# A change to a kernel

A Trainium2 kernel in raw Bass. Each change is traced through the code before it is run; then its result is given, and at the end why.

## The inputs

From the reference program:

~~~python
D_MODEL = 2048
BATCH = 1
SEQ = 256
DEPTH = 2
HEAD_DIM = 128
BLOCK = 128
WINDOW = 128
RMS_EPS = 1e-6
NEG_INF = -1e30
SWA_HEADS = 8
SWA_KV_HEADS = 2
SWA_WIDTH = SWA_HEADS * HEAD_DIM
SWA_KV_WIDTH = SWA_KV_HEADS * HEAD_DIM
MLA_HEADS = 4
MLA_NOPE_DIM = 128
MLA_ROPE_DIM = 64
MLA_V_DIM = 128
MLA_Q_RANK = 384
MLA_KV_RANK = 256
MLA_WIDTH = MLA_HEADS * MLA_V_DIM
ROPE_THETA = 10000.0
DIFF_HEADS = 4
DIFF_QK_DIM = 64
DIFF_V_DIM = 128
DIFF_QK_WIDTH = DIFF_HEADS * 2 * DIFF_QK_DIM
DIFF_WIDTH = DIFF_HEADS * DIFF_V_DIM
D_MIX = SWA_WIDTH + MLA_WIDTH + DIFF_WIDTH
SPLIT_SIZES = (SWA_WIDTH, SWA_KV_WIDTH, SWA_KV_WIDTH, SWA_WIDTH,
               MLA_Q_RANK, MLA_KV_RANK, MLA_ROPE_DIM, MLA_WIDTH,
               DIFF_QK_WIDTH, DIFF_QK_WIDTH, DIFF_WIDTH, DIFF_WIDTH)
SPLIT_OFFSETS = tuple(int(o) for o in np.cumsum(SPLIT_SIZES)[:-1])
D_IN = int(sum(SPLIT_SIZES))
DEPTH_2 = 1
H_A = 8
DH_A = 64
DILATED_PATTERNS = ((128, 1), (512, 4), (2048, 16))
H_C = 8
def setup_inputs(seed=0):
    out = dict(first_inputs(seed))
    for name, value in second_inputs(seed + 1).items():
        if name != "x":
            out[name + "_2"] = value
    return out
def setup_inputs(seed=0):
    import zlib
    import numpy as np
    out = dict(_drawn_inputs(seed))
    spreads = {}
    factors = {'norm_g': 3.264,
     'swa_sink': 59.488,
     'mla_q_norm': 8.0,
     'mla_kv_norm': 8.0,
     'diff_lambda': 3.19,
     'diff_subln': 5.437,
     'norm1_g_2': 7.158,
     'norm2_g_2': 5.288,
     'ada_b_2': 2.746,
     'dn_norm_g_2': 8.0,
     'attn_sinks_2': 49.472,
     'router_group_b_2': 38.617,
     'router_expert_b_2': 36.041,
     'final_norm_g_2': 20.987}
    for name, (base, spread) in spreads.items():
        noise = np.random.default_rng([zlib.crc32(name.encode()), seed]).standard_normal(out[name].shape)
        drawn = base * np.exp(spread * noise) if base else spread * noise
        out[name] = __import__('jax').numpy.asarray(drawn.astype(out[name].dtype))
    for name, factor in factors.items():
        out[name] = (out[name] * factor).astype(out[name].dtype)
    return out
~~~

## The kernel

This version passes the check below. Parts that the changes do not touch are left out, as marked.

~~~python
import math
from contextlib import ExitStack
import numpy as np
import concourse.bass as bass
from concourse import mybir
from concourse.alu_op_type import AluOpType as ALU
P = 128
S = 256
TT = S // P
D = 2048
KB = D // P
LAYERS = 2
U = 512
HALF = 8 * U
RING = 4
AQ, AK, AV, AG, CQ, CKV, KR, BG, DQ, DK, DV, DG, D_IN = 0, 1024, 1280, 1536, 2560, 2944, 3200, 3264, 3776, 4288, 4800, 5312, 5824
REST = D_IN - 11 * U
QR_K, KVR_K = 3, 2
UQ, UKV = 768, 1024
EPS = 1e-6
BIG = 1e32
A2Q, A2K, A2V, BQ, BK, BV, BZ, BB, BA, C2Q, C2K, C2V, N_IN = 0, 512, 1024, 1536, 2048, 2560, 3584, 4608, 4616, 4624, 5136, 5264, 5392
ORDER = (5, 6, 11, 7, 8, 9, 10, 0, 2, 3, 1, 4)
SLOPES8 = [2.0 ** -(i + 1) for i in range(8)]
SLOPES4 = [2.0 ** -(2 * (i + 1)) for i in range(4)]
SC128, SC64, SC192 = 128 ** -0.5, 64 ** -0.5, 192 ** -0.5
MAGIC = 12582912.0
TWO_PI_A = 6.28125
TWO_PI_B = float(np.float32(2 * math.pi - 6.28125))
TWO_PI_C = 2 * math.pi - 6.28125 - TWO_PI_B
G_, QN_, SK_, LP_, SB_, LC_, SMALL = 0, 16, 21, 29, 285, 413, 415
C_ID, C_FREQ, C_SEL, C1 = 0, 128, 160, 161
class Parts:
    pass
class Tally:
    def __init__(self, base=0, first=0):
        self.base, self.n = base, first
    def next(self, by=1):
        self.n += by
        return self.base + self.n
    def now(self):
        return self.base + self.n
PER = dict(hu=0, ta=32, td=18, tdr=18, pja=16, xo=4, s=20, m=20, e=20, c=4, o=16, q=6, rin=6, rout=6, yh=4)
NARROW = ORDER.index(11)
UNITS = 16
PIECES_IN = [4 if s == NARROW else 8 for s in range(UNITS)]
FIRST = [sum(PIECES_IN[:s]) for s in range(UNITS + 1)]
NPC = FIRST[UNITS]
AHEAD = 2
WIDE = 1024
HI_RING = 4
OUT_HALVES = ((0, 1), (1, 1), (0, 0), (1, 0), (2, 1), (2, 0), (3, 1), (3, 0))
UNIT_TASKS = {4: [("mla_rope", 0)], 5: [("soft", "M0"), ("soft", "M1")], 6: [("out", "M0"), ("prep_d", 0)],
              7: [("gates_d", 0), ("out", "M1"), ("soft", "D0"), ("soft", "D1")], 8: [("out", "D0"), ("soft", "D2"), ("out", "D1")],
              9: [("soft", "D3"), ("out", "D2"), ("prep_w", 0)], 10: [("out", "D3"), ("soft", "W0"), ("soft", "W1"), ("out", "W0")],
              11: [("prep_w", 1), ("soft", "W2"), ("out", "W1"), ("y", (5, 4, 7, 6))],
              12: [("soft", "W3"), ("out", "W2"), ("y", (0, 1)), ("out", "W3"), ("y", (2,))], 13: [("y", (3,))]}
# ... lines 58 to 71 stand in the diff
X_AT = {0: (14, 1), 1: (14, 5), 2: (15, 4), 3: (0, 4)}
def steps_of(kind, arg):
    if kind == "out":
        return 2 if arg[0] == "D" else 4
    return {"mla_rope": 6, "prep_d": 4, "prep_w": 2 if arg else 3, "soft": 2, "gates_d": 0, "y": len(arg) if kind == "y" else 0}[kind]
def places():
    at = {}
    for s, tasks in UNIT_TASKS.items():
        keys = [(kind, arg, i) for kind, arg in tasks for i in range(steps_of(kind, arg))]
        assert len(keys) == len(FIXED[s]), s
        at.update((key, FIRST[s] + n) for key, n in zip(keys, FIXED[s]))
    return at
PLACE = places()
def ahead_of(n):
    return min(n + AHEAD, max(n, min(x for x in FIRST if x > n) - 1))
class Halves:
    def __init__(self):
        self.order, self.loaded, self.slot, self.free = [], {}, {}, {}
        count, user = [0] * RING, [None] * RING
        n = 0
        for l in range(LAYERS):
            for s in range(UNITS):
                mine = []
                for j in range(1 if s == NARROW else 2):
                    key = ("w", l, s, j) if s < 12 else ("o", l, 2 * (s - 12) + j)
                    mine.append((key, n % 3, ("piece", l * NPC + FIRST[s] + 4 * j + 4)))
                    n += 1
                for key, slot, done in mine:
# ... lines 100 to 106 stand in the diff
        self.order += late
        for p in range(UNITS2):
            for j in (0, 1):
                self.take(("w2", p, j), (1 - j if p + j else 2), ("piece", Q2 + 8 * p + 4 * j + 4), count, user)
        for h in range(8):
            self.take(("o2", h), h % RING, ("piece", O2 + FREED2[h]), count, user)
    def take(self, key, slot, done, count, user):
        count[slot] += 16
        self.slot[key], self.loaded[key], self.free[key] = slot, count[slot], user[slot]
        user[slot] = done
Q2, UNITS2 = LAYERS * NPC, 11
O2 = Q2 + 8 * UNITS2
PIECES_ALL = O2 + 32
SEEN = ((0, 0), (0, 1), (1, 1))
KROWS2 = (4, 5, 6, 7, 8, 9, 10, 11, 0, 1, 2, 3, 12, 13, 14, 15)
OUT2 = ((0, 0), (1, 0), (0, 1), (1, 1), (2, 0), (2, 1), (3, 0), (3, 1))
PIECES2 = [(h, i) for h in (0, 1) for i in range(4)] + [(2, 0), (2, 1), (2, 2), (3, 0), (3, 1), (2, 3), (3, 2), (3, 3)] + \
    [(h, i) for h in (4, 5, 6, 7) for i in range(4)]
FREED2 = [max(r for r, (h, i) in enumerate(PIECES2) if h == n) + 1 for n in range(8)]
DONE2 = [max(FREED2[h] for h in range(8) if OUT2[h][0] == c) for c in range(4)]
FIRST2 = [min(r for r, (h, i) in enumerate(PIECES2) if OUT2[h][0] == c) for c in range(4)]
TURNS2 = (2, 3, 4, 5, 0, 1, 6, 7)
HALVES = Halves()
def piece(q):
    if q >= O2:
        h, i = PIECES2[q - O2]
        k = 8 * OUT2[h][1] + 2 * i
        return LAYERS, UNITS2 + OUT2[h][0], i, ("o2", h), i * WIDE, KROWS2[k:k + 2], U
    if q >= Q2:
        p, i = divmod(q - Q2, 8)
        width = min(U, N_IN - ORDER2[p] * U)
        return LAYERS, p, i, ("w2", p, i // 4), i % 4 * 2 * width, range(2 * i, 2 * i + 2), width
    l, r = divmod(q, NPC)
    s = max(i for i in range(UNITS) if FIRST[i] <= r)
    i = r - FIRST[s]
    if s == NARROW:
        return l, s, i, ("w", l, s, 0), i * 4 * REST, range(4 * i, 4 * i + 4), REST
    if s < 12:
        return l, s, i, ("w", l, s, i // 4), i % 4 * WIDE, range(2 * i, 2 * i + 2), U
    h = 2 * (s - 12) + i // 4
    k = 8 * OUT_HALVES[h][1] + 2 * (i % 4)
    return l, s, i, ("o", l, h), i % 4 * WIDE, range(k, k + 2), U
CH = 64
K_LEV, K_U, K_NEG, K_ONE = 0, 6 * P, 7 * P, 8 * P
ORDER2 = (9, 4, 3, 5, 6, 0, 1, 10, 7, 8, 2)
EARLY = 4
PIECES = 8
GAPS = [("gates", 0, 0)] + [(kind, t, n) for t in range(TT) for kind, n in
        [("expand", 0), ("gram", 0), ("first", 0)] + [(x, i) for i in range(1, 6) for x in ("x", "grow")] +
        [("apply", 0), ("qdec", 0)] + [(x, c) for c in (0, 1) for x in ("new", "state")]]
LONG_BEHIND = {("expand", 0): 2, ("gram", 0): 2, ("expand", 1): 3, ("gram", 1): 2}
GAPS_AT = [40 + sum(LONG_BEHIND.get(g[:2], 1) for g in GAPS[:k]) for k in range(len(GAPS))]
CONV = (BK, BQ, BV, BV + U)
STEPS2 = [((0, i), "h", i + 3) for i in range(1, 5)] + [((0, 7), "cw", 0), ((1, 1), "gates_in", 0)]
for c, (to, taps, silu, back) in enumerate((((2, 2), ((2, 3), (2, 4), (2, 5), (2, 6)), (2, 7), (3, 2)),
                                            ((3, 3), ((3, 4), (3, 5), (3, 6), (3, 7)), (4, 0), (4, 2)),
                                            ((4, 3), ((4, 4), (4, 5), (4, 6), (4, 7)), (5, 0), (5, 2)),
                                            ((5, 3), ((5, 4), (5, 5), (5, 6), (5, 7)), (6, 1), (6, 3)))):
    STEPS2 += [(to, "to", c), (silu, "silu", c), (back, "back", c)] + [(at, "tap", (c, 3 - n)) for n, at in enumerate(taps)]
STEPS2 += [((4, 3), "norm_in", 0), ((4, 6), "norm", 0)] + [(divmod(at, 8), "delta", g) for at, g in zip(GAPS_AT, GAPS)]
STEPS2 = [sorted((x for x in STEPS2 if x[0][0] == p), key=lambda x: x[0]) for p in range(len(ORDER2))]
COPIED = ("x", "apply", "qdec")
PAIRS2 = [("A", g) for g in range(4)] + [("C", g) for g in range(4)]
def levels_of(m):
    return [m.cb[:, :, :].rearrange("p k n -> p (k n)")[:, i * P:(i + 1) * P] for i in range(4)] + \
           [m.ropeq[:, :, :, :].rearrange("p t h n -> p (t h n)")[:, i * P:(i + 1) * P] for i in range(2)]
def second_buffers(m):
    rq = m.ropeq[:, :, :, :].rearrange("p t h n -> p (t h n)")
    m.level = [x[:, 0:CH] for x in levels_of(m)]
    m.eye = levels_of(m)[0][:, CH:P]
    m.uincl, m.neg = rq[:, 2 * P:3 * P], rq[:, 3 * P:3 * P + CH]
    m.ones = m.ropet[:, :, :, :].rearrange("p t h n -> p (t h n)")[:, 0:P]
    m.rel = {"A": m.dist[:, :, :], "C": m.distm[:, :, :]}
# ... lines 180 to 227 left out
def second_sync(m, sp):
    a, ring = m.a, m.ring
    sp.wait_ge(m.o_used, LAYERS * PER["o"] + 1)
    sp.dma_start(m.fn_late, a["final_norm"][D // 2:D].rearrange("(a n) -> a n", a=1).partition_broadcast(P)).then_inc(m.fn_in, 16)
    w, wo = a["w_in_2"][0], a["w_out_2"][0]
    def half(key, src, width):
        if HALVES.free[key]:
            sp.wait_ge(m.pc_used, HALVES.free[key][1])
        i = HALVES.slot[key]
# ... lines 237 to 242 left out
    for dst, src in ((lev, a["cst2"][:, 0:4 * P]), (rq, a["cst2"][:, 4 * P:8 * P]), (m.ones, a["cst2"][:, 8 * P:9 * P]),
                     (m.dist[:, :, :].rearrange("p t n -> p (t n)"), a["rel_a"]),
                     (m.distm[:, :, :].rearrange("p t n -> p (t n)"), a["rel_c"]), (m.ada_part[:, :], a["cnt_a"]),
# ... lines 246 to 250 left out
    for p, u in enumerate(ORDER2):
        if p == 0:
            continue
# ... lines 254 to 256 left out
    for n in range(8):
# ... lines 258 to 260 left out
        if n == 6:
            sp.wait_ge(m.o_used, LAYERS * PER["o"] + 16 + 1)
# ... lines 263 to 265 left out
def second_gpsimd(nc, m, pool, split_to, x_scaled):
    n = LAYERS * PER["rin"] + 1
# ... lines 268 to 281 left out
def second_tensor(nc, m, pe):
    PROJ, HT, QK, X, Y, bank, ident = m.PROJ, m.HT, m.QK, m.X, m.Y, m.bank, m.ident
    mm = nc.tensor.matmul
    ta, td = Tally(LAYERS * PER["ta"], 1), Tally(LAYERS * PER["td"], 1)
    pjc = LAYERS * PER["pja"]
# ... lines 287 to 520 left out
    s_n, o_n, e_n, y_n = LAYERS * PER["s"], LAYERS * PER["o"], LAYERS * PER["e"], 0
# ... lines 522 to 545 left out
    def out(n):
        nonlocal o_n
        kind, g = PAIRS2[n]
        pe.wait_ge(m.o_used, o_n + 1)
# ... lines 550 to 686 left out
def second_scalar(nc, m, act, ACT, split_to):
    A_ = nc.scalar.activation
    PROJ, bank, X, Y = m.PROJ, m.bank, m.X, m.Y
    ta = Tally(LAYERS * PER["ta"])
# ... lines 691 to 709 left out
    for rows, at in zip(m.g_rows, (2 * D, 5 * D)):
# ... lines 711 to 771 left out
    for p, u in enumerate(ORDER2):
        width = min(U, N_IN - u * U)
        for at, kind, arg in STEPS2[p]:
            if kind in ("gates_in", "silu", "back", "delta"):
                to(*at)
            if kind == "gates_in":
                act.wait_ge(m.pj_copied, LAYERS * PER["pja"] + 1)
# ... lines 779 to 787 left out
            elif kind == "back":
# ... lines 789 to 792 left out
                if arg < 2:
                    act.wait_ge(m.td_copied, LAYERS * PER["td"] + 1 + 5 + arg)
# ... lines 795 to 802 left out
    m_n, y_n = LAYERS * PER["m"], 0
# ... lines 804 to 826 left out
    def evac(n):
        act.wait_ge(m.o_ready, LAYERS * PER["o"] + 2 * n + 2)
        kb = n if n < 4 else n + 8
        A_(m.y_pair2(kb // 2, "hi")[:, kb % 2 * S:kb % 2 * S + S], bank[7][:, 0:S], ACT.Copy).then_inc(m.o_used, 2)
# ... lines 831 to 902 left out
def second_vector(nc, m, dve, AX, steps0):
    V = nc.vector
    PROJ, bank, X, Y, HT = m.PROJ, m.bank, m.X, m.Y, m.HT
    steps = steps0
    td = Tally(LAYERS * PER["tdr"])
    def link(ins):
        nonlocal steps
        steps += 1
        ins.then_inc(m.dve_step, 1)
        dve.wait_ge(m.dve_step, steps)
# ... lines 913 to 915 left out
    rr = LAYERS * PER["rout"]
# ... lines 917 to 931 left out
    for j in range(8):
        if j % 2:
            dve.wait_ge(m.td_ready, td.next())
        else:
            dve.wait_ge(m.ta_ready, LAYERS * PER["ta"] + j // 2 + 1)
# ... lines 937 to 946 left out
    dve.wait_ge(m.ta_copied, LAYERS * PER["ta"] + 1 + 5)
# ... lines 948 to 956 left out
    def delta(kind, t, n):
# ... lines 958 to 989 left out
        for b in (0, 1):
# ... lines 991 to 993 left out
            if kind in COPIED:
                continue
# ... lines 996 to 1070 left out
    for p, u in enumerate(ORDER2):
        for at, kind, arg in STEPS2[p]:
# ... lines 1073 to 1078 left out
            elif kind == "back":
                copy(PROJ[:, 1, CONV[arg]:CONV[arg] + U], m.free_bank(p, 1)[:, :])
                turns += 1
                dve.wait_ge(m.td_copied, LAYERS * PER["td"] + td.n + 1)
                dve.wait_ge(m.ta_copied, LAYERS * PER["ta"] + turns)
# ... lines 1084 to 1089 left out
    dve.wait_ge(m.pj_copied, LAYERS * PER["pja"] + UNITS2 - 1)
# ... lines 1091 to 1099 left out
    s_n, e_n, y_n = LAYERS * PER["s"], LAYERS * PER["e"], 0
# ... lines 1101 to 1107 left out
    def soft(n):
# ... lines 1109 to 1127 left out
    def weights_of(n):
# ... lines 1129 to 1131 left out
        for i in (0, 1):
# ... lines 1133 to 1135 left out
            if kind == "A":
# ... lines 1137 to 1141 left out
                dve.wait_ge(m.c_ready, LAYERS * PER["c"] + h + 1)
# ... lines 1143 to 1155 left out
    def sums_parts(n):
        dve.wait_ge(m.o_used, LAYERS * PER["o"] + 1 + 2 * n + 2)
# ... lines 1158 to 1162 left out
    soft(0)
    copy(HT[:, 6:8, :], bank[7][:, :])
    soft(1)
# ... lines 1166 to 1173 left out
    soft(2)
# ... lines 1175 to 1178 left out
    soft(3)
    sums_parts(1)
    weights_of(3)
    soft(4)
    sums_parts(2)
    weights_of(4)
    soft(5)
    sums_parts(3)
    weights_of(5)
    soft(6)
    sums_parts(4)
    weights_of(6)
    soft(7)
# ... lines 1192 to 1260 left out
def moe_buffers(m):
# ... lines 1262 to 1272 left out
    m.hid = m.dist[:, :, :].rearrange("p t n -> p (t n)")
    m.hs = m.distm[:, :, :].rearrange("p t n -> p (t n)")
# ... lines 1275 to 1289 left out
def moe_sync(m, sp):
# ... lines 1291 to 1303 left out
    for n, src in enumerate(body_loads(0)):
# ... lines 1305 to 1309 left out
        if n == 0:
            sp.wait_ge(m.o_used, LAYERS * PER["o"] + 8 + 1)
        if n == 1:
            sp.wait_ge(m.o_used, LAYERS * PER["o"] + 16 + 1)
# ... lines 1314 to 1316 left out
        if NS <= n < NS + 4:
# ... lines 1318 to 1326 left out
            continue
# ... lines 1328 to 1336 left out
def moe_gpsimd(nc, m, pool):
    def root(n, lo, hi):
        pool.wait_ge(m.rin_ready, LAYERS * PER["rin"] + 3 + n)
# ... lines 1340 to 1482 left out
def moe_scalar(nc, m, act, ACT):
    A_ = nc.scalar.activation
    X, Y, bank = m.X, m.Y, m.bank
    act.wait_ge(m.rms_ready, LAYERS * PER["rout"] + 4)
# ... lines 1487 to 1542 left out
def moe_vector(nc, m, dve, AX, steps0):
    V = nc.vector
    X, Y, bank = m.X, m.Y, m.bank
    steps = steps0
    def link(ins):
        nonlocal steps
        steps += 1
        ins.then_inc(m.dve_step, 1)
        dve.wait_ge(m.dve_step, steps)
    rr = LAYERS * PER["rout"] + 3
# ... lines 1553 to 1696 left out
def program(nc, ctx, a, out):
# ... lines 1698 to 1721 left out
    dist = sb("dist", [P, TT, S])
    distm = sb("dist_masked", [P, TT, S])
# ... lines 1724 to 1760 left out
    in_small, in_pos, half_ready, angles_ready, setup_a, mod_out = (
        sem(n) for n in ("small_in", "pos_in", "half_ready", "angles_ready", "setup_a", "mod_out"))
# ... lines 1763 to 1766 left out
    o_ready, o_used, sq_ready, rin_ready, rms_ready = (
        sem(n) for n in ("o_ready", "y_ready", "squares_ready", "rms_in_ready", "rms_ready"))
    cn_ready, rope_ready, lam_in, lam_ready, cur_ready = (
        sem(n) for n in ("c_normed", "rope_ready", "lam_in", "lam_exp", "small_cur_ready"))
    dve_step = sem("dve_step")
# ... lines 1772 to 1776 left out
    m.X, m.HT, m.PROJ, m.Y, m.QK, m.PB, m.PT, m.dist, m.distm, m.cb = (
        X, HT, PROJ, Y, QK, PB, PT, dist, distm, cb)
# ... lines 1779 to 1785 left out
    m.c_ready, m.o_ready, m.o_used, m.sq_ready, m.rin_ready, m.rms_ready, m.dve_step, m.half_ready = (
        c_ready, o_ready, o_used, sq_ready, rin_ready, rms_ready, dve_step, half_ready)
# ... lines 1788 to 1869 left out
    def weights(q, parts):
        _, _, _, key, at, ks, width = piece(q)
        return (ring_r if parts else ring)[:, HALVES.slot[key], at:at + len(ks) * width]
# ... lines 1873 to 1888 left out
    def _(sp):
        def freed(key):
            if HALVES.free[key]:
                kind, value = HALVES.free[key]
                assert kind == "piece"
                sp.wait_ge(pc_used, value)
        def half(key, src):
            freed(key)
            i = HALVES.slot[key]
# ... lines 1898 to 1910 left out
        for key in HALVES.order:
            kind, l = key[0], key[1]
            if kind == "w":
                _, _, s, j = key
                half(key, a["w_in_rest"][l] if s == NARROW else w_in_d[l, ORDER[s], j])
                if l and s == 0 and j == 1:
                    up_weights(l)
            elif kind == "a":
                h = key[1]
# ... lines 1920 to 1930 left out
            else:
                h = key[2]
                half(key, w_out_d[l, OUT_HALVES[h][0], OUT_HALVES[h][1]])
# ... lines 1934 to 1989 left out
    def _(pe):
# ... lines 1991 to 2015 left out
        def by_hi(q, v, first):
            l, u, i, key, _, ks, width = piece(q)
# ... lines 2018 to 2028 left out
        def by_lo(q, v, end):
            l, u, i, key, _, ks, width = piece(q)
# ... lines 2031 to 2063 left out
        def scores(kind, h, comp):
            pe.wait_ge(s_used, s.now())
            s.next()
            group = "W1" if kind == "W" and h >= 4 else kind
# ... lines 2068 to 2084 left out
        def weighted(value):
            pe.wait_ge(o_used, o.now())
# ... lines 2087 to 2131 left out
        def steps(l, u):
            out, v = [], evacuations(u - 1)
            for kind, arg in UNIT_TASKS.get(u, ()):
# ... lines 2135 to 2141 left out
                elif kind in ("prep_d", "prep_w"):
                    cols = (DQ, DQ + 2 * P, DK, DK + 2 * P) if kind == "prep_d" else ((AQ, AQ + 2 * P, AK), (AQ + 4 * P, AQ + 6 * P))[arg]
                    group = "D" if kind == "prep_d" else ("W", "W1")[arg]
# ... lines 2145 to 2149 left out
                elif kind == "soft":
                    do = [lambda h=h, arg=arg: begin(l, arg, *h) for h in heads(arg)]
                elif kind == "y":
                    of = {0: "W0", 1: "W1", 2: "W2", 3: "W3"}
                    do = [lambda j=j: (pe.wait_ge(o_used, 1 + 16 * l + (8 if j >= 4 else 10 + 2 * j)), y_pairs(l, j)) for j in arg]
                else:
                    for i, (k, h, _) in enumerate(heads(arg)):
# ... lines 2157 to 2160 left out
                        if arg == "M0" and i == 0:
                            do.append(lambda at=at: (pe.wait_ge(ada_used, ADA_FIRST[l][6]), weighted(lambda kt: PROJ[:, kt, at:at + P])))
                            continue
# ... lines 2164 to 2167 left out
        for l in range(LAYERS):
            for u in range(12):
                def bank_free():
                    v = sums(u)
                    if u >= 7:
                        pe.wait_ge(ada_used, ADA_FIRST[l][u])
# ... lines 2174 to 2182 left out
                    mla_norm(l)
                    mla_up(l)
            def out_free(col):
                if col == 0:
                    pe.wait_ge(ada_used, ADA_FIRST[l][12])
                pe.wait_ge(pj_copied, 16 * l + 15 + col) if col < 2 else pe.wait_ge(xo, 1 + 4 * l + col - 1)
            for u in range(12, UNITS):
                later = steps(l, u)
                for n in range(3) if l < LAYERS - 1 else ():
                    if X_AT[n][0] == u:
                        later.append((X_AT[n][1], lambda n=n: x_chunk(l + 1, n)))
                unit(l, u, later, out_free)
        assert ta.n - 1 == LAYERS * PER["ta"] and td.n - 1 == LAYERS * PER["td"], (ta.n, td.n)
        assert s.n - 1 == LAYERS * PER["s"] and e.n == LAYERS * PER["e"] and o.n - 1 == LAYERS * PER["o"] and c.n == LAYERS * PER["c"]
        second_tensor(nc, m, pe)
        moe_tensor(nc, m, pe)
    @block.scalar
    def _(act):
        A_ = nc.scalar.activation
        act.sem_inc(ta_copied, 1)
        act.dma_start(c_rows, a["c_2"][0].rearrange("(b c) -> b c", c=P)).then_inc(c_in, 16)
        act.dma_start(cst[:, :], a["cst1"]).then_inc(in_cst, 16)
        act.dma_start(small_all[:, :], a["small"]).then_inc(in_small, 16)
        act.dma_start(posi[:, :], a["pos_cols"]).then_inc(in_pos, 16)
        act.dma_start(PT[:, :, :, :].rearrange("p a b c -> p (a b c)").bitcast(i32)[:, 0:S],
                      a["positions"].rearrange("(a n) -> a n", a=1).partition_broadcast(P)).then_inc(in_pos, 16)
        act.wait_ge(c_in, 16)
        A_(c_rows, c_rows, ACT.Silu).then_inc(c_ready_, 1)
        act.wait_ge(c_ready_, 1)
        act.dma_start(c_act[0, :].rearrange("(b c) -> b c", c=P), c_rows).then_inc(c_out, 16)
        act.wait_ge(in_small, 16)
        ta, pj, mr, o = Tally(), Tally(), Tally(), Tally()
        split = 0
        def split_to(q):
            nonlocal split
            while split <= min(q, PIECES_ALL - 1):
                _, u, i, key, _, _, _ = piece(split)
                if i % 4 == 0:
                    act.wait_ge(w_in[HALVES.slot[key]], HALVES.loaded[key])
                if split >= HI_RING:
                    act.wait_ge(pc_used, split - HI_RING + 1)
                A_(rounded(split), weights(split, False), ACT.Copy).then_inc(w_hi_ready, 1)
                split += 1
        def copy(dst, src):
            act.wait_ge(ta_ready, ta.next())
            A_(dst, src, ACT.Copy).then_inc(ta_copied, 1)
        def squares(n):
            at = (CQ, AQ, AQ + U, DV)[n]
            for t in range(TT):
                last = A_(PROJ[:, t, at:at + U], X[:, t, n * U:(n + 1) * U], ACT.Square, accum_out=ssx[:, 0, t, n:n + 1])
            if n == 3:
                last.then_inc(sq_ready, 1)
            else:
                last.then_inc(sqx_ready, 1)
        def x_rounded(l, n):
            for j in (2 * n, 2 * n + 1):
                if j % 2 == 0:
                    act.wait_ge(ta_ready, ta.next())
                else:
                    act.wait_ge(td_ready, PER["tdr"] * l + (j + 1) // 2)
                ps = psTD if j % 2 else psTA
                for b in (0, 1):
                    last = A_(HT_r[:, 2 * j + b, :], ps[:, b * S:(b + 1) * S], ACT.Copy, scale=small(l, G_ + 2 * j + b, 1))
                last.then_inc(x_hi_ready, 1)
        def evac(l, v, out, width, silu, scaled):
            for t in range(TT):
                src = bank[2 * (v % 2) + t]
                cuts = [(0, silu[0], ACT.Copy), (silu[0], silu[1], ACT.Silu), (silu[1], width, ACT.Copy)]
                for lo, hi, f in cuts:
                    if hi > lo:
                        last = A_(out(t, lo, hi), src[:, lo:hi], f, **({"scale": rms[:, t:t + 1]} if scaled else {}))
# ... lines 2254 to 2259 stand in the diff
                        (ropeq[:, 0, :, :].rearrange("p h n -> p (h n)") if t else PB[:, 1, 1, :])
                    last = A_(junk, PROJ[:, t, at:at + w], ACT.Square, accum_out=ss[:, 2 + 2 * i + t:3 + 2 * i + t])
            last.then_inc(sq_ready, 1)
        def mla_up(l):
            for n, (lo, hi) in enumerate(((0, 512), (512, 768))):
                act.wait_ge(pj_ready, pj.next())
                evac(l, 3 + n, lambda t, x, y: mlaq[:, t, lo + x:lo + y], hi - lo, (0, 0), False)
            for n in (0, 1):
                act.wait_ge(pj_ready, pj.next())
                evac(l, 5 + n, lambda t, x, y: mlakv[:, t, n * U + x:n * U + y], U, (0, 0), False)
        def task(l, kind, arg):
            to = lambda i: split_to(l * NPC + ahead_of(PLACE[kind, arg, i]))
            if kind == "mla_rope":
                for i, dst in ((0, QK[:, 5:7, :]), (2, QK[:, 9:11, :]), (4, QK[:, 13:15, :])):
                    to(i)
                    copy(dst, psTA[:, :])
            elif kind == "prep_d":
                to(0)
                copy(QK[:, 0:2, :], psTA[:, :])
                to(2)
                act.wait_ge(ta_ready, ta.next())
                for c, r in enumerate(ROWS):
                    last = A_(QK[r, KEYS_D[c]:KEYS_D[c] + 2, :], psTA[r, :], ACT.Copy)
                last.then_inc(ta_copied, 1)
            elif kind == "prep_w":
                for i, dst in ((0, QK[:, 0:2, :]),) if arg else ((0, QK[:, 8:10, :]), (2, QK[:, 12:14, :])):
                    to(i)
                    copy(dst, psTA[:, :])
            elif kind == "soft":
                pbuf, (_, mm, nm, den, es, _) = PBS[buffer_of(arg)], STATS[buffer_of(arg)]
                for i, (k, h, _) in enumerate(heads(arg)):
                    to(i)
                    act.wait_ge(m_ready, mr.next())
                    if k == "W":
                        A_(es[:, i, :], mm[:, i, :], ACT.Exp, bias=small(l, SK_ + h, 1), scale=-1.0)
                    sc = {"M": SC192, "D": SC64, "W": SC128}[k]
                    for t in range(TT):
                        last = A_(pbuf[:, i, t, :], pbuf[:, i, t, :], ACT.Exp, bias=nm[:, i, t:t + 1], scale=sc,
                                  accum_out=den[:, i, t:t + 1])
                    last.then_inc(e_ready, 1)
            elif kind == "out":
                for i in range(1 if arg[0] == "D" else 2):
                    to(2 * i)
                    copy(PT[:, :, :, :], psTA[:, :])
                    n = o.next()
                    if arg[0] == "D":
                        to(1)
                        act.wait_ge(o_ready, n)
                        rec = STATS[buffer_of(arg)][5]
                        for t in range(TT):
                            last = A_(ropeq[:, t, 0:2, :].rearrange("p h n -> p (h n)"), psO[:, t * P:(t + 1) * P], ACT.Square,
                                      scale=rec[:, 0, t:t + 1], accum_out=ss[:, 6 + t:7 + t])
                        last.then_inc(sq_ready, 1)
            elif kind == "y":
                for i, j in enumerate(arg):
                    if j % 2 == 0:
                        to(i)
                        act.wait_ge(ta_ready, ta.next())
                        A_(y_pair(j, "hi"), psTA[:, :], ACT.Copy).then_inc(y_hi_ready, 1)
        def last_squares(n):
            act.wait_ge(xo, 1 + 4 * (LAYERS - 1) + n + 1)
            if n:
                act.wait_ge(m.x_squared, n)
            for t in range(TT):
                last = A_(m.junk1(t, 0), X[:, t, n * U:(n + 1) * U], ACT.Square, accum_out=ssx[:, 0, t, n:n + 1])
            if n == 3:
                act.wait_ge(m.xf_half, 1)
                last = A_(m.junk1(0, 1), m.xf[:, 0, n * U:(n + 1) * U], ACT.Square, accum_out=ssx[:, 1, 0, n:n + 1])
            last.then_inc(m.x_squared, 1)
        def spill(l, n):
            act.wait_ge(xo, 1 + 4 * l + n + 1)
# ... lines 2331 to 2333 left out
        for l in range(LAYERS):
            q = l * NPC
            if l == 0:
# ... lines 2337 to 2343 left out
                act.wait_ge(angles_ready, 1)
                A_(sinT[:, :, :], dist[:, 0, 0:64].rearrange("p (t n) -> p t n", t=TT), ACT.Sin).then_inc(setup_a, 1)
                A_(cosT[:, :, :], dist[:, 1, 0:64].rearrange("p (t n) -> p t n", t=TT), ACT.Sin).then_inc(setup_a, 1)
# ... lines 2347 to 2353 left out
            for p, u in enumerate(ORDER):
                split_to(q + FIRST[p + 1] + AHEAD)
                act.wait_ge(pc_used, q + FIRST[p + 1])
                if p == 0:
                    act.wait_ge(rms_ready, PER["rout"] * l + 1)
# ... lines 2359 to 2393 left out
        assert ta.n == LAYERS * PER["ta"] and mr.n == LAYERS * PER["m"], (ta.n, mr.n)
# ... lines 2395 to 2397 left out
    def _(dve):
        V = nc.vector
        steps = 0
        def link(ins):
            nonlocal steps
            steps += 1
            ins.then_inc(dve_step, 1)
            dve.wait_ge(dve_step, steps)
        dve.sem_inc(td_copied, 1)
        dve.sem_inc(s_used, 1)
        dve.sem_inc(o_used, 1)
# ... lines 2409 to 2412 left out
        def angles():
# ... lines 2414 to 2426 left out
            link(V.tensor_scalar(dist[:, 0, 0:64], ang, -3.1415925, 3.1415925, ALU.max, ALU.min))
# ... lines 2428 to 2430 left out
            V.tensor_scalar(dist[:, 1, 0:64], r_, -3.1415925, 3.1415925, ALU.max, ALU.min).then_inc(angles_ready, 1)
# ... lines 2432 to 2443 left out
        def x_remainder(l, n):
            if l:
                dve.wait_ge(spilled[n], 16 * l)
            if n == 3:
                dve.wait_ge(sq_ready, PER["q"] * l + 1)
# ... lines 2449 to 2494 left out
        def task(l, u, kind, arg):
# ... lines 2496 to 2520 left out
            elif kind == "prep_w":
                copy(QK[:, 2:4, :] if arg else QK[:, 10:12, :], psTD[:, :])
                after(l, u, kind, arg, 0)
            elif kind == "soft":
                pbuf, (mx, mm, nm, _, _, _) = PBS[buffer_of(arg)], STATS[buffer_of(arg)]
                for i, (k, h, _) in enumerate(heads(arg)):
# ... lines 2527 to 2530 left out
                    elif k == "D":
                        ins = V.scalar_tensor_tensor(pb, dist[:, :, :], -SLOPES4[h] / SC64, ps, ALU.mult, ALU.add)
                    else:
                        ins = V.scalar_tensor_tensor(pb, distm[:, :, :], -SLOPES8[h] / SC128, ps, ALU.mult, ALU.add)
                    ins.then_inc(s_used, 1)
                    dve.wait_ge(s_used, s_c.next())
                    link(V.tensor_reduce(mx[:, i, :], pb, AX.X, ALU.max))
                    if k == "W":
                        link(V.tensor_scalar(mm[:, i, :], mx[:, i, :], SC128, small(l, SK_ + h, 1), ALU.mult, ALU.max))
                        last = V.tensor_scalar(nm[:, i, :], mm[:, i, :], -1.0, None, ALU.mult)
                    else:
                        last = V.tensor_scalar(nm[:, i, :], mx[:, i, :], -(SC192 if k == "M" else SC64), None, ALU.mult)
                    last.then_inc(m_ready, 1)
                    after(l, u, kind, arg, i)
            elif kind == "diff":
                pbuf, (_, _, _, den, _, rec) = PBS[buffer_of(arg)], STATS[buffer_of(arg)]
                dve.wait_ge(e_ready, e.next(2))
                link(V.reciprocal(rec[:, :, :], den[:, :, :]))
                link(V.scalar_tensor_tensor(rec[:, 1, :], rec[:, 1, :], lam[:, 1:2], den[:, 0, :], ALU.mult, ALU.mult))
                for t in range(TT):
                    last = V.scalar_tensor_tensor(pbuf[:, 0, t, :], pbuf[:, 1, t, :], rec[:, 1, t:t + 1], pbuf[:, 0, t, :], ALU.mult, ALU.add)
                last.then_inc(c_ready, 1)
                after(l, u, kind, arg, 0)
            elif kind == "out" and arg[0] == "D":
                h = int(arg[1])
                dve.wait_ge(sq_ready, q_.next())
                mean(6, 8, P).then_inc(rin_ready, 1)
                dve.wait_ge(rms_ready, rr.next())
                rec = STATS[buffer_of(arg)][5]
                link(V.tensor_tensor(rec[:, 0, :], rec[:, 0, :], rms[:, 6:8], ALU.mult))
                dve.wait_ge(o_ready, o.next())
                for t in range(TT):
                    g = PROJ[:, t, DG + h * P:DG + (h + 1) * P]
                    last = V.scalar_tensor_tensor(g, psO[:, t * P:(t + 1) * P], rec[:, 0, t:t + 1], g, ALU.mult, ALU.mult)
                last.then_inc(o_used, 1)
            elif kind == "out":
                _, _, _, den, es, rec = STATS[buffer_of(arg)]
                dve.wait_ge(pj_copied, 16 * l + v)
                for i, (k, h, _) in enumerate(heads(arg)):
                    dve.wait_ge(e_ready, e.next())
                    if k == "W":
                        link(V.tensor_tensor(den[:, i, :], den[:, i, :], es[:, i, :], ALU.add))
                    link(V.reciprocal(rec[:, i, :], den[:, i, :]))
                    dve.wait_ge(o_ready, o.next())
                    for t in range(TT):
                        at = (BG if k == "M" else AG) + h * P
                        g = PROJ[:, t, at:at + P]
                        last = V.scalar_tensor_tensor(g, psO[:, t * P:(t + 1) * P], rec[:, i, t:t + 1], g, ALU.mult, ALU.mult)
                    last.then_inc(o_used, 1)
                    after(l, u, kind, arg, i)
            elif kind == "y":
                for i, j in enumerate(arg):
                    if j % 2 == 0:
                        dve.wait_ge(y_hi_ready, y_n.next())
                    else:
                        dve.wait_ge(td_ready, tdr.next())
                        link(V.tensor_copy(y_pair(j, "hi"), psTD[:, :]))
                        td_c.next()
                    ps, cop = (psTD, td_copied) if j % 2 else (psTA, ta_copied)
                    V.tensor_tensor(y_pair(j, "lo"), ps[:, :], y_pair(j, "hi").bitcast(f32), ALU.subtract).then_inc(cop, 1)
                    after(l, u, kind, arg, i)
        mod_at = Parts()
        mod_at.k, mod_at.table, mod_at.c = 0, {}, None
        def columns(part):
            dve.wait_ge(ada_used, 48 * (part + 1))
            link(V.tensor_reduce(mod_sum, mod_parts.rearrange("p f n -> p n f"), AX.X, ALU.add))
            for i, dst in enumerate(((m.shc[:, :], m.gsc[:, :], m.g_cols[0]), (m.shc2, m.gsc2, m.g_cols[1]))[part]):
                last = V.tensor_tensor(dst, mod_sum[:, i * KB:(i + 1) * KB], ada_b[:, (3 * part + i) * KB:(3 * part + i + 1) * KB], ALU.add)
            last.then_inc(m.mod_cols, 1)
        def mods(l, p, to=None):
            by_unit = 6 <= p < 12
            c_sums = bank[2 * ((sums(p) + 1) % 2)][:, :] if by_unit else psO[:, :]
            to = 4 * ADA_LOADS[l][p] if to is None else to
            while mod_at.k < to:
                h, b = ADA_FIRST[l][p] + mod_at.k // 4, mod_at.k % 4
                ph, g = divmod(h, 12)
                here = (ph, l, p) if by_unit else (ph, l + (p >= 12))
# ... lines 2608 to 2613 stand in the diff
                    link(V.tensor_copy(c_sums, c_wide[ph % 2]))
                    mod_at.c = here
                if b == 0:
                    dve.wait_ge(a_in[h % 2], 16 * (h // 2 + 1))
                w = ada_place(h)[:, b * U:(b + 1) * U]
                at = 4 * g + b
                ins = V.scalar_tensor_tensor(w, w, 1.0, c_sums, ALU.mult, ALU.mult, accum_out=mod_parts[:, ph % 4, at:at + 1])
                mod_at.k += 1
                if b == 3:
                    ins.then_inc(ada_used, 1)
                    if h % 48 == 47:
                        columns(h // 48)
        def after(l, p, *at):
            if at in mod_at.table:
                mods(l, p, mod_at.table[at])
        def scaled(n):
            dve.wait_ge(xo, 1 + 4 * (LAYERS - 1) + n + 1)
            c = slice(n * U, (n + 1) * U)
            if n == 2:
                dve.wait_ge(m.fn_in, 32)
            for t in range(TT):
                last = V.tensor_tensor(m.xf[:, t, c], X[:, t, c], m.fn_of(n), ALU.mult)
            link(last)
            if n:
                dve.wait_ge(m.xf_ready, n)
            if n == 3:
                dve.sem_inc(m.xf_half, 1)
            for t in range(1 if n == 3 else 0, TT):
                last = V.scalar_tensor_tensor(m.junk1(t, 1), m.xf[:, t, c], 1.0, m.xf[:, t, c], ALU.mult, ALU.mult, accum_out=ssx[:, 1, t, n:n + 1])
            last.then_inc(m.xf_ready, 1)
        def add_x(l, n):
            dve.wait_ge(pc_used, l * NPC + (FIRST[13] + 4 if n == 0 else FIRST[13 + n]))
            if n == 0:
                dve.wait_ge(x_back, 16 * (l + 1))
            for t in range(TT):
                x = X[:, t, n * U:(n + 1) * U]
                last = V.tensor_tensor(x, x, bank[2 * (n % 2) + t][:, :], ALU.add)
            last.then_inc(xo, 1)
        y_n = Tally()
        for l in range(LAYERS):
            q = l * NPC
            if l == 0:
                dve.wait_ge(in_small, 16)
                for n in range(4):
                    x_remainder(l, n)
            else:
                add_x(l - 1, 3)
                x_remainder(l, 3)
            q_.next()
            link(V.tensor_reduce(rin[:, 0:2], ssx[:, 0, :, :], AX.X, ALU.add))
            V.tensor_scalar(rin[:, 0:2], rin[:, 0:2], 1.0 / D, EPS, ALU.mult, ALU.add).then_inc(rin_ready, 1)
            rr.next()
            lp = small(l, LP_, 256).rearrange("p (a b n) -> p a b n", a=2, b=2)
            prod = ropet[:, :, :, :].rearrange("p t h n -> p (t h n)")[:, 0:P].rearrange("p (a n) -> p a n", a=2)
            link(V.tensor_tensor(prod, lp[:, :, 0, :], lp[:, :, 1, :], ALU.mult))
            V.tensor_reduce(lam[:, 0:2], prod, AX.X, ALU.add).then_inc(lam_in, 1)
            link(V.tensor_scalar(small(l, SB_, P), small(l, SB_, P), small(l, LC_ + 1, 1), None, ALU.mult))
            if l == 0:
                angles()
                dve.wait_ge(setup_a, 2)
                for t in range(TT):
                    last = V.tensor_scalar(dist[:, t, :], prow, posp[:, t:t + 1], None, ALU.subtract)
# ... lines 2676 to 2682 stand in the diff
            mod_at.k = 0
            mods(l, 0)
            for p, u in enumerate(ORDER):
                tasks = [x for kind, arg in UNIT_TASKS.get(p + 1, ())
                         for x in ([("diff", arg)] if kind == "out" and arg[0] == "D" else []) + [(kind, arg)]]
                soft_here = {arg for kind, arg in tasks if kind == "soft"}
                early = [x for x in tasks if x[0] == "diff" and x[1] not in soft_here]
                tasks = early[1:] + [x for x in tasks if x not in early]
                if early:
                    task(l, p + 1, *early[0])
                mod_at.k, mod_at.table = 0, MOD_AT.get(p + 1, {})
                if p == NARROW - 1:
                    mla_norm(l)
                    mla_gains(l)
                if p == NARROW:
                    rotations(l)
                mods(l, p + 1, mod_at.table.get("begin", 0) if p + 1 in MOD_AT else None)
                for kind, arg in tasks:
                    task(l, p + 1, kind, arg)
                mods(l, p + 1)
            for kind, arg in UNIT_TASKS[13]:
                task(l, 13, kind, arg)
            if l == LAYERS - 1:
                dve.wait_ge(m.mod_cols, 1)
                V.scalar_tensor_tensor(m.gsc[:, :], m.gsc[:, :], 1.0, small_all[:, LAYERS * SMALL:LAYERS * SMALL + KB], ALU.add, ALU.mult).then_inc(m.cols_in, 1)
                dve.wait_ge(m.fn_in, 16)
            mod_at.k = 0
            onward = lambda n: x_remainder(l + 1, n) if l < LAYERS - 1 else scaled(n)
            mods(l, 13, 8)
            add_x(l, 0)
            mods(l, 13)
            add_x(l, 1)
            mod_at.k = 0
            mods(l, 14, 8)
            onward(0)
            mods(l, 14)
            onward(1)
            add_x(l, 2)
            mod_at.k = 0
            mods(l, 15)
            onward(2)
        add_x(LAYERS - 1, 3)
        scaled(3)
        assert tdr.n == LAYERS * PER["tdr"] and q_.n == LAYERS * PER["q"] and rr.n == LAYERS * PER["rout"], (tdr.n, steps, q_.n, rr.n)
        steps2 = second_vector(nc, m, dve, AX, steps)
        moe_vector(nc, m, dve, AX, steps2)
def host_constants():
    c = np.zeros((P, C1), np.float32)
    c[:, C_ID:C_ID + P] = np.eye(P, dtype=np.float32)
    c[:, C_FREQ:C_FREQ + 32] = np.float32(10000.0) ** (-np.arange(0, 64, 2, dtype=np.float32) / np.float32(64))
    c[0:P:32, C_SEL] = 1.0
    lam = [0.8 - 0.6 * math.exp(-0.3 * l) for l in range(LAYERS)]
    return {"cst1": c, **second_constants(), **moe_constants()}
def small_inputs(i):
    lam = [0.8 - 0.6 * math.exp(-0.3 * l) for l in range(LAYERS)]
    out = np.zeros((P, LAYERS * SMALL + 2 * KB + 1 + 6 * KB), np.float32)
    out[:, LAYERS * SMALL + 2 * KB] = i["dn_norm_g_2"][0]
    out[:, LAYERS * SMALL + 2 * KB + 1:] = i["ada_b_2"].reshape(6 * KB, P).T
    out[:, LAYERS * SMALL:LAYERS * SMALL + KB] = i["norm1_g_2"].reshape(KB, P).T
    out[:, LAYERS * SMALL + KB:LAYERS * SMALL + 2 * KB] = i["norm2_g_2"].reshape(KB, P).T
    for l in range(LAYERS):
        x = out[:, l * SMALL:(l + 1) * SMALL]
        x[:, G_:G_ + KB] = i["norm_g"][l].reshape(KB, P).T
        x[:, QN_:QN_ + 3] = i["mla_q_norm"][l].reshape(3, P).T
        x[:, QN_ + 3:QN_ + 5] = i["mla_kv_norm"][l].reshape(2, P).T
        x[:, SK_:SK_ + 8] = i["swa_sink"][l]
        x[:, LP_:LP_ + 256] = i["diff_lambda"][l].reshape(256)
        x[:, SB_:SB_ + 128] = i["diff_subln"][l]
        x[:, LC_:LC_ + 2] = (lam[l], 1.0 - lam[l])
    return out
def laid_out(name, x):
# ... lines 2754 to 2794 left out
~~~

## The check

Each version is built for the chip and then run in the instruction-level simulator with its race detector on. The run must end, and the outputs must be finite and agree with the reference within bounds. A version can fail by a data race, a semaphore race, a deadlock, NaN or inf, wrong values, a read of memory that it has not written, or a refusal by the build. The simulator fills memory that was never written with NaN and refuses most reads of bytes that still belong to an earlier tile.

## Change 1, to the kernel above

~~~diff
--- before.py
+++ after.py
@@ -58,14 +58,15 @@
 FIXED = {4: (1, 2, 3, 4, 5, 6), 5: (2, 3, 4, 5), 6: (1, 2, 2, 3, 4, 5, 6, 7), 7: (1, 2, 2, 3, 4, 5, 6, 7), 8: (2, 3, 4, 5, 6, 7),
          9: (2, 3, 4, 5, 5, 6, 7), 10: (1, 2, 2, 3, 4, 5, 6, 7, 7, 8), 11: (1, 2, 2, 3, 4, 5, 5, 6, 6, 7, 7, 8),
          12: (1, 2, 3, 4, 4, 5, 5, 6, 6, 7, 7, 8, 8), 13: (2,)}
-ADA_LOADS = ((4,) * 7 + (2,) * 5 + (0, 4, 4, 2), (4,) * 7 + (2,) * 5 + (0, 4, 4, 2))
+ADA_LOADS = ((2,) + (4,) * 6 + (2,) * 6 + (4, 4, 2), (4,) * 7 + (2,) * 6 + (4, 4, 0))
+ADA_OPENING = ((), ((0,), (1,)), ((2, 3, 4),), ((5, 6, 7), (8, 9, 10)))
 ADA_FIRST = [[sum(sum(x) for x in ADA_LOADS[:l]) + sum(ADA_LOADS[l][:u]) for u in range(UNITS + 1)] for l in range(LAYERS)]
 MOD_AT = {4: {("mla_rope", 0, 0): 4, ("mla_rope", 0, 1): 9}, 5: {("soft", "M0", 0): 2, ("soft", "M0", 1): 5, ("soft", "M1", 0): 9},
           6: {("out", "M0", 0): 3, ("out", "M0", 1): 8, ("prep_d", 0, 0): 14},
           7: {("out", "M1", 0): 2, ("out", "M1", 1): 4, ("soft", "D0", 0): 6, ("soft", "D0", 1): 8},
           8: {"begin": 3, ("soft", "D2", 0): 5, ("soft", "D2", 1): 8}, 9: {"begin": 3, ("soft", "D3", 0): 5, ("soft", "D3", 1): 8},
           10: {"begin": 2, ("soft", "W0", 0): 4, ("soft", "W0", 1): 6, ("soft", "W1", 0): 8},
-          11: {("prep_w", 1, 0): 2, ("soft", "W2", 0): 4, ("soft", "W2", 1): 6, ("out", "W1", 0): 8}}
+          11: {("prep_w", 1, 0): 2, ("soft", "W2", 0): 4, ("soft", "W2", 1): 6, ("out", "W1", 0): 8}, 12: {}}
 KEY_M = (15, 4)
 KEYS_D = (4, 8)
 ROWS = (slice(0, 64), slice(64, 128))
@@ -100,7 +101,12 @@
                     self.take(key, slot, done, count, user)
                 mod = [("a", h) for h in range(ADA_FIRST[l][s], ADA_FIRST[l][s + 1])]
                 mine = [key for key, _, _ in mine]
-                self.order += mine if l + s == 0 else mine[0:1] + late + mine[1:2]
+                if l == 0 and s < len(ADA_OPENING):
+                    for key, loads in zip(mine, ADA_OPENING[s] or ((), ())):
+                        self.order += [key] + [("a", h) for h in loads]
+                    late = [("a", h) for h in range(ADA_OPENING[s][-1][-1] + 1, ADA_FIRST[0][s + 1])] if s else []
+                    continue
+                self.order += mine[0:1] + late + mine[1:2]
                 soon = len(mod) // 2 if s < UNITS - 1 else len(mod)
                 self.order += mod[0:soon]
                 late = mod[soon:]
@@ -2254,6 +2260,7 @@
             last.then_inc(pj_copied, 1)
         def mla_norm(l):
             act.wait_ge(pj_copied, 16 * l + 2)
+            act.wait_ge(angles_ready, 2)
             for i, (at, w) in enumerate(((CQ, 384), (CKV, 256))):
                 for t in range(TT):
                     junk = PB[:, :, :, :].rearrange("p a t n -> p (a t n)")[:, t * 384:t * 384 + w] if i == 0 else \
@@ -2608,6 +2615,8 @@
                 if mod_at.c != here:
                     if by_unit:
                         dve.wait_ge(pj_copied, 16 * l + sums(p))
+                    elif p == 12:
+                        dve.wait_ge(o_used, PER["o"] * (l + 1) + 1)
                     if h:
                         dve.wait_ge(ada_used, h)
                     dve.wait_ge(cw_in[ph % 2], 16 * (ph // 2 + 1))
@@ -2676,7 +2685,8 @@
                 link(last)
                 link(V.scalar_tensor_tensor(dist[:, :, :], dist[:, :, :], -1.0, dist[:, :, :], ALU.mult, ALU.max))
                 link(V.tensor_scalar(distm[:, :, :], dist[:, :, :], float(P), BIG, ALU.is_gt, ALU.mult))
-                link(V.tensor_tensor(distm[:, :, :], distm[:, :, :], dist[:, :, :], ALU.add))
+                V.tensor_tensor(distm[:, :, :], distm[:, :, :], dist[:, :, :], ALU.add).then_inc(angles_ready, 1)
+                dve.wait_ge(angles_ready, 2)
             dve.wait_ge(lam_ready, l + 1)
             link(V.tensor_tensor(lam[:, 0:1], lam[:, 3:4], lam[:, 2:3], ALU.subtract))
             link(V.tensor_tensor(lam[:, 1:2], lam[:, 0:1], small(l, LC_, 1), ALU.subtract))
~~~

### Trace

1. Hunks in order.
   - `ADA_LOADS` is redistributed over units. `ADA_OPENING` is new. `MOD_AT` gains `12: {}`.
   - `Halves` gets a special queue order for layer 0, units 0 to 3.
   - Scalar `mla_norm` gains `act.wait_ge(angles_ready, 2)`.
   - `mods` gains a wait on `o_used` for p == 12, where `c_sums` is `psO`.
   - The `distm` add swaps its `link` for an increment of `angles_ready` and a wait for 2.

2. Counts. Layer 0 is 2 + 6·4 + 6·2 + 4 + 4 + 2 = 48 over 1+6+6+3 = 16 entries. Layer 1 is 28 + 12 + 8 = 48 over 7+6+3 = 16 entries. The total of 96 matches `columns` firing at h = 47 and h = 95. `ADA_FIRST[0]` is 0, 2, 6, 10, 14, 18, 22, 26, 28, 30, 32, 34, 36, 38, 42, 46, 48. `ADA_FIRST[1]` at units 12 to 16 is 86, 88, 92, 96, 96.

3. Is any load lost or doubled in `HALVES.order`?
   - s=0: `() or ((), ())` zips both halves with nothing, and late is [].
   - s=1: w, a0, w, a1; late = 2..5, unused.
   - s=2 is `NARROW` (ORDER.index(11) = 2) with one half, and one tuple: w, a2, a3, a4; late = 5..9, unused.
   - s=3: w, 5, 6, 7, w, 8, 9, 10; late = range(11, 14).
   - s=4 takes the normal path: w, 11, 12, 13, w, 14, 15.
   Every h appears once and ascending. `take` still runs before `continue`, so slots and counts do not change. At layer 0, s=15, mod is 46, 47 and `soon` is 2. At layer 1, s=15, mod is empty.

4. Can the opening deadlock? The wait of an "a" load is in left-out lines. Parity `a_in[h % 2]` suggests that load h follows use of h-2, and the trace takes that as a working assumption.
   - DVE uses 0, 1 in `mods(0,0)`; 2..5 in `mods(0,1)`; 6..9 in `mods(0,2)`; 10..13 in `mods(0,3)`.
   - Half w(3,0) sits after load 4, which needs h=2, and half w(3,1) after load 7, which needs h=5. Both uses precede vector `mla_norm`.
   - Loads 8..10 need 6..8 used, which follow `mla_norm` at p=1. That needs units 0 to 2, whose weights are queued earlier. Scalar's look-ahead at p=2, `FIRST[3] + 2`, touches only w(3,0).
   - w(4,0) sits after load 10, needing h=8, used before `rotations`. w(4,1) sits after 13, needing h=11 in `mods(0,3)`. Scalar's look-ahead at p=3, `FIRST[4] + 2`, needs only w(4,0).
   No cycle appears.

5. Do the `MOD_AT` targets fit the loads per unit? Units 4 and 6 still have four loads (16 parts, targets up to 9 and 14); unit 5 has 16 parts and targets up to 9. Units 7 to 11 have 8 parts and targets up to 8. For unit 12, membership makes the opening call `mods(l, 12, 0)`, which does nothing; after the tasks `mods(l, 12)` runs 8 parts. Without `12: {}` the parts would run before `out W2`; the entry puts them after it.

6. Is `psO` free at p=12? DVE copies `c_wide` over `psO`. PE writes it in `weighted` for W2 and W3, and ScalarE reads it only for D heads. M gives 4 `o_used` increments per layer, D 4, W 8: 16 in all, plus the initial 1. The last W3 gate product makes it 16(l+1)+1, exactly the new wait. Those increments come from DVE after `o_ready`, so PE has finished, and the wait also closes the same-engine read before the overwrite. D's square precedes its `sq_ready`, consumed earlier by DVE.

7. Who writes `psO` next? In layer 1, M0 waits for `ADA_FIRST[1][6]` = 72, beyond all 48 of layer 0. In layer 0, M0 waits for 22, and parts of p ≤ 5 are h = 0..21. After layer 1, the second program's `psO` users are largely left out. DVE finishes h=95 in `mods(1,14)`, earlier than the previous p=15.

8. Does `c_sums` hold the right phase?
   - The key is `(ph, l, p)` or `(ph, l + (p >= 12))`. Unit 3 crosses h=12, so `here` changes and the copy is redone after `ada_used` 12.
   - Unit 6 crosses at h=24: key (1,0,6) becomes (2,0,6), recopied after `ada_used` 24 into the same free bank.
   - At p=12, h=36 gives (3,1) against (2,0,11), so a copy occurs; p=13 to 15 reuse it. Layer 1, p=0 gives (4,1), another copy.
   - Layer 1, h=84 starts ph 7 at p=11: (7,1,11). At p=12 it is (7,2), copied again. Good.

9. PE bank waits. For u ≥ 7 PE waits for `ADA_FIRST[l][u]`, all parts through unit u-1. `out_free(0)` waits for `ADA_FIRST[l][12]`, 36 in layer 0, covering unit 11's by-unit bank. Unit 12's parts no longer sit in that number, but they use `psO`, not a projection bank. PE is not made to wait on parts that follow its own unit 12 work.

10. Is there a cycle at the tail? The queue is: s=12 o0, 35, o1, 36; s=13 o2, 37, o3, 38, 39; s=14 o4, 40, 41, o5, 42, 43; s=15 o6, 44, 45, o7, 46, 47.
   - Load 38 needs h=36, used after unit 12's tasks. Those need o0, o1 and at most o2, o3, all ahead of it.
   - `add_x(l, 0)` follows h=38, 39 and, besides `x_back`, needs only unit 13's first four pieces. o4 precedes 40 and reuses o1's slot.
   - h=44, 45 sit behind o6, which reuses o3's slot; DVE has by then passed `add_x(l, 1)`. h=46, 47 sit behind o7, which reuses o4's slot; `add_x(l, 2)` has waited for that unit.
   The chain moves forward.

11. `angles_ready`. Increment 1 lets scalar compute the sines. DVE gives increment 2 only after `dve.wait_ge(setup_a, 2)`, which follows scalar's wait for 1, so the wait for 1 cannot be met by the second increment. Scalar's wait for 2 comes later, and DVE reaches that increment before any need of `mla_norm`. In layer 1 the value stays at 2. DVE's own wait for 2 gives completion of the `distm` write, as `link` did, and `steps` is a running count handed to `second_vector`, so one fewer stays consistent.

12. What does the scalar wait protect? `mla_norm` writes `PB` and `ropeq` as junk, plausibly where `prow` or angle scratch lives. The alias is left out. The wait only adds order.

13. `columns(1)` now runs at p=14 of layer 1. It waits for `ada_used` 96, its own parts. `mod_parts` rows for ph 4..7 reuse those of ph 0..3, which `columns(0)` consumed before. The homes of `m.gsc2`, `m.shc2` and `ada_place(h)` are left out. If `ada_place` varies with the unit, a moved load could land on live bytes; no printed line shows it.

14. Weighing. Counts, order, phase keys and deadlock paths close. The riskiest new access is the DVE write of `c_sums` into `psO` at p=12, closed by `dve.wait_ge(o_used, PER["o"] * (l + 1) + 1)`. The remaining doubt is the hidden placement of the loads, where a data race would be the likely failure. A pass is expected.

Verdict before the run: it passes the check (chance of passing: 76 in 100).

### Result

The version passed the check. It also gave the right result on a Trainium2 chip.

## Why change 1 passed

A near version failed with a data race:

~~~text
RaceCondition: Single-core race (core 0)
WRITE(bank5) without proper synchronization with prior op READ(bank5) which is DVE instruction #384, but this WRITE is only synchronized with DVE instructions through #383.
Prior Instruction I-13934 : DVE TensorScalarPtr wait:S[o_ready]>=16 out=[dt.float32@proj_set+2432:[[11648, 128], [1, 128]]] in=[dt.float32@bank5_set:[[512, 128], [1, 128]], dt.float32@row_stats2_set+22:[[24, 128], [1, 1]], dt.float32@proj_set+2432:[[11648, 128], [1, 128]]] op0=AluOpType.mult reverse0=False op1=AluOpType.mult reverse1=False apply_transpose=False is_tensor_scalar_addr=False is_scalar_tensor_tensor=True is_tensor_tensor_scan=False negate_second_output=False 
[cut]
~~~

From that version to this one:

~~~diff
--- before.py
+++ after.py
@@ -2616,4 +2616,6 @@
                     if by_unit:
                         dve.wait_ge(pj_copied, 16 * l + sums(p))
+                    elif p == 12:
+                        dve.wait_ge(o_used, PER["o"] * (l + 1) + 1)
                     if h:
                         dve.wait_ge(ada_used, h)
~~~

Layer 0's `ADA_LOADS` now gives unit 12 two loads, where the old tuple gave 0, and `12: {}` makes them run after unit 12's tasks. Because `by_unit` stops before 12, `c_sums` is then `psO`. Since h = 36 starts phase 3, the key (3, 1) differs from (2, 0, 11), so `V.tensor_copy(c_sums, c_wide[ph % 2])` overwrites `psO` after head W7's gate products have read it, with only the `("y", (2,))` task between them.

The line that orders this is `dve.wait_ge(o_used, PER["o"] * (l + 1) + 1)`. The initial increment plus 4 M, 4 D and 8 W heads make 17 in layer 0, so the wait is met only when the last product signals.

The near version lacks only that branch. Its prior read waits `o_ready>=16` and updates `proj_set+2432`, which is `AG` 1536 + 7 × 128, so it is W7's product at t = 0. The write to `bank5` was synchronised through DVE #383 and not #384. The message cuts off the writer; likely it is the copy into `c_sums`. Of the waits that remain before the copy, the one on `ada_used` covers only earlier loads, and the one on `cw_in` is for the DMA that brings in `c_wide`.

The rule comes from the message: the checker wants a semaphore order even for this overwrite after a read. What the near version does on a chip is not run.

The trace in hindsight. The forecast was right. Step 6 decided it: it counted 16 increments per layer plus the initial 1 and named both the same-engine read and the line that closes it. Steps 4, 12 and 13 rested partly on left-out lines: the wait of an "a" load, where `prow` lives, and the homes of `ada_place(h)` and `m.gsc2`. The pass settles in the simulator that those lines cause no deadlock or race in this version. It does not confirm step 4's assumed h-2 rule or step 12's guess about what `angles_ready` 2 protects. The chip run gave the right result.

To carry over. When work is moved to a later unit and its scratch becomes a shared PSUM bank, count the semaphore of that bank's last reader up to the new write, even when reader and writer are on the same VectorE queue.
